# A change to a kernel

A Trainium2 kernel in raw Bass. Each change is traced through the code before it is run; then its result is given, and at the end why.

## The inputs

From the reference program:

~~~python
D_MODEL = 4096
BATCH = 1
SEQ = 256
DEPTH = 1
DEC_BATCH = 1
DEC_SEQ = 32
PAST_LEN = 128
CHUNK = 64
N_META = 16
EPS = 1e-6
V_HEAD = 128
QK_NOPE = 128
QK_ROPE = 64
Q_LORA = 1536
KV_LORA = 512
MLA_HEADS = (D_MODEL // 2) // V_HEAD
MLA_WIDTH = MLA_HEADS * V_HEAD
ATTN_SCALE = (QK_NOPE + QK_ROPE) ** -0.5
ROPE_THETA = 10000.0
Q_BLOCK = 128
ML_DV = 512
ML_DQK = 256
ML_HEADS = (D_MODEL // 2) // ML_DV
ML_WIDTH = ML_HEADS * ML_DV
ML_BLOCK = 16
D_MIX = MLA_WIDTH + ML_WIDTH
OFF_CQ = 0
OFF_CKV = OFF_CQ + Q_LORA
OFF_KPE = OFF_CKV + KV_LORA
OFF_MQ = OFF_KPE + QK_ROPE
OFF_MK = OFF_MQ + ML_HEADS * ML_DQK
OFF_MV = OFF_MK + ML_HEADS * ML_DQK
OFF_MO = OFF_MV + ML_WIDTH
OFF_MI = OFF_MO + ML_WIDTH
OFF_MF = OFF_MI + ML_HEADS
OFF_ZA = OFF_MF + ML_HEADS
OFF_ZB = OFF_ZA + MLA_WIDTH
IN_COLS = OFF_ZB + ML_WIDTH
kernel_name = 'hymba_mla_mlstm_streaming_step'
_drawn_inputs = setup_inputs
def setup_inputs(seed: int = 0) -> dict:
    key = jax.random.key(seed)
    ks = jax.random.split(key, 24)
    nrm = lambda k, shape, s=1.0: s * jax.random.normal(k, shape, jnp.float32)
    gain = lambda k, shape: 1.0 + 0.02 * jax.random.normal(k, shape, jnp.float32)
    return {
        'x_prompt': nrm(ks[0], (BATCH, SEQ, D_MODEL)),
        'x_sample': nrm(ks[1], (DEC_BATCH, DEC_SEQ, D_MODEL)),
        'cache_ckv': nrm(ks[2], (DEC_BATCH, PAST_LEN, KV_LORA)),
        'cache_kpe': nrm(ks[3], (DEC_BATCH, PAST_LEN, QK_ROPE)),
        'state_C': nrm(ks[4], (DEC_BATCH, ML_HEADS, ML_DQK, ML_DV), 0.1),
        'state_n': nrm(ks[5], (DEC_BATCH, ML_HEADS, ML_DQK), 0.5),
        'state_m': nrm(ks[6], (DEC_BATCH, ML_HEADS)),
        'meta_tokens': nrm(ks[7], (N_META, D_MODEL)),
        'norm_gain': gain(ks[8], (D_MODEL,)),
        'w_in': nrm(ks[9], (D_MODEL, IN_COLS), D_MODEL ** -0.5),
        'b_igate': nrm(ks[10], (ML_HEADS,), 0.1),
        'b_fgate': 3.0 + nrm(ks[11], (ML_HEADS,), 0.1),
        'q_a_norm': gain(ks[12], (Q_LORA,)),
        'w_q_up': nrm(ks[13], (Q_LORA, MLA_HEADS * (QK_NOPE + QK_ROPE)), Q_LORA ** -0.5),
        'q_nope_norm': gain(ks[14], (QK_NOPE,)),
        'q_rope_norm': gain(ks[15], (QK_ROPE,)),
        'kv_a_norm': gain(ks[16], (KV_LORA,)),
        'k_rope_norm': gain(ks[17], (QK_ROPE,)),
        'w_kv_up': nrm(ks[18], (KV_LORA, MLA_HEADS * (QK_NOPE + V_HEAD)), KV_LORA ** -0.5),
        'k_nope_norm': gain(ks[19], (QK_NOPE,)),
        'ml_out_norm': gain(ks[20], (ML_HEADS, ML_DV)),
        'w_out': nrm(ks[21], (D_MIX, D_MODEL), D_MIX ** -0.5),
    }
def setup_inputs(seed=0):
    import zlib
    import numpy as np
    out = dict(_drawn_inputs(seed))
    spreads = {}
    factors = {'q_a_norm': 8.0,
     'q_nope_norm': 8.0,
     'q_rope_norm': 8.0,
     'kv_a_norm': 2.787,
     'k_rope_norm': 2.83,
     'k_nope_norm': 8.0,
     'ml_out_norm': 8.0}
    for name, (base, spread) in spreads.items():
        noise = np.random.default_rng([zlib.crc32(name.encode()), seed]).standard_normal(out[name].shape)
        drawn = base * np.exp(spread * noise) if base else spread * noise
        out[name] = __import__('jax').numpy.asarray(drawn.astype(out[name].dtype))
    for name, factor in factors.items():
        out[name] = (out[name] * factor).astype(out[name].dtype)
    return out
~~~

## The kernel

This version passes the check below. Parts that the changes do not touch are left out, as marked.

~~~python
from contextlib import ExitStack
import concourse.bass as bass
import numpy as np
from concourse import mybir
D_MODEL = 4096
SEQ, DEC, PAST, N_META = 256, 32, 128, 16
KV_LORA, Q_LORA, ROPE = 512, 1536, 64
MLA_HEADS, NOPE, V_HEAD = 16, 128, 128
ML_HEADS, DQK, DV = 4, 256, 512
OFF_CQ = 0
OFF_CKV = OFF_CQ + Q_LORA
OFF_KPE = OFF_CKV + KV_LORA
# ... lines 13 to 72 left out
PHASES = [
# ... lines 74 to 80 left out
    ("step", 7, (2, 2, 2, 1, 3, 5, 4, 3)),
# ... lines 82 to 100 left out
def use(phase, bank, nth=0, i=0):
    before, uses = BASE[phase]
# ... lines 103 to 140 left out
    for (c0, _), s, (at, width) in zip(TOK, ML_KEYS, MLW):
        q = NT - width + np.arange(width)
        same = (s[:, None] < C_SAMPLE) == (q[None, :] < C_SAMPLE)
# ... lines 144 to 151 left out
    for at, name in ((G_X, "norm_gain"), (G_QA, "q_a_norm"), (G_KVA, "kv_a_norm"), (G_MLO, "ml_out_norm"),
                     (G_QN, "q_nope_norm"), (G_KN, "k_nope_norm"), (G_N0, "state_n")):
        rows = np.asarray(inputs[name]).reshape(-1, P)
        t[:, at:at + len(rows)] = rows.T
    for at, name in ((G_QR, "q_rope_norm"), (G_KR, "k_rope_norm")):
# ... lines 157 to 159 left out
def hymba_step(nc, x_prompt, x_sample, cache_ckv, cache_kpe, state_C, state_n, state_m, meta, norm_gain,
# ... lines 161 to 167 left out
    with ctx:
# ... lines 169 to 336 left out
        cq_sqh, cq_sql, q_sqh, q_sql, k_sqh, k_sql = (sem(n) for n in (
            "cq_square_hi", "cq_square_lo", "q_square_hi", "q_square_lo", "k_square_hi", "k_square_lo"))
        q_sq, q_rs, q_fin = (sem(n) for n in ("q_squares", "q_rstd", "q_normed"))
        k_sq, k_rs, k_fin = (sem(n) for n in ("k_squares", "k_rstd", "k_normed"))
# ... lines 341 to 375 left out
        def _(sp):
# ... lines 377 to 472 left out
            def step_rows(n):
                def between(m):
                    if m == 3:
                        turn_rows("step", n - 2, n - 1)
# ... lines 477 to 497 left out
            def ml(b0, h):
                for n in range(KT // 2):
# ... lines 500 to 503 left out
                    if h == 0 and n == 3:
                        turn_rows("step", 6, 7)
# ... lines 506 to 568 left out
        def landed(before, local, extra=0, dmas=1):
# ... lines 570 to 586 left out
        def steps(n, now, after, hooks=lambda k: None):
# ... lines 588 to 599 left out
        def _(act):
# ... lines 601 to 640 left out
                    done, (t, q) = k // 2, divmod(k // 2, SQ_PARTS)
                    n, w = X_TOK[t][1], D_MODEL // SQ_PARTS
                    for b in range(len(X_BLOCKS)):
                        if done == 0:
                            act.wait_ge(x_in[b], 16 * X_PIECES[b])
                    if done == 0:
                        act.wait_ge(eps_set, 2)
                    else:
                        act.wait_ge(xsq, done)
                    nc.scalar.activation(junk[0:n, :], xt[0:n, t, q * w:q * w + w], ACT.Square,
                                         accum_out=xss[0:n, SQ_PARTS * t + q:SQ_PARTS * t + q + 1]).then_inc(xsq, 1)
            def row_rstd(k):
                if k == 12:
                    act.wait_ge(free[4], use("rms", 4) + 1)
                    nc.scalar.activation(rB[:, :], vB[:, :], ACT.Ln).then_inc(rln, 1)
                    act.wait_ge(rln, 1)
                    nc.scalar.activation(rB[:, :], rB[:, :], ACT.Exp, scale=-0.5).then_inc(rB_d, 1)
            steps(KT, cq_units(1), cq_units(2), x_squares)
            cq_evict(1)
            steps(KT, cq_units(2), cq_units(3), row_rstd)
            cq_evict(2)
            def ckv_hooks(k):
                if 1 <= k < 1 + KQ:
                    t = k - 1
                    act.wait_ge(free[1], use("ckv", 1))
                    act.wait_ge(free[3], use("ckv", 3))
                    if t >= 2:
                        act.wait_ge(cq_ssm, t - 1)
                    nc.scalar.activation(cqsh[:, t % 2, :], cqraw[:, t, :], ACT.Square).then_inc(cq_sqh, 1)
                if k == 16:
                    act.wait_ge(free[4], use("ckv", 4) + 1)
                    nc.scalar.activation(rs3[:, 0, :], rs3[:, 0, :], ACT.Ln).then_inc(cq_rs, 1)
                    act.wait_ge(cq_rs, 1)
                    nc.scalar.activation(rs3[:, 0, :], rs3[:, 0, :], ACT.Exp, scale=-0.5).then_inc(cq_rs, 1)
                if 18 <= k < 18 + KQ:
                    t = k - 18
                    act.wait_ge(cq_n, t + 1)
                    nc.scalar.copy(cqhi[:, t, :], cqraw[:, t, :]).then_inc(cq_hi, 1)
            def narrow_units(k):
                unit(U_NAR + k, k, landed(T_NAR, k, 0, 2), 288)
            def pair_units(n):
                def split(k):
                    unit(U_PAIR + n * PAIR_UNITS + k, k, landed(T_PAIR, k, n * pair_turns), 384 if k < KQ else 512)
                return split
            steps(KT, lambda k: unit(U_CKV + k, k, landed(T_CKV, k)), narrow_units, ckv_hooks)
            def rstd(dst, src, scale, bank_no, used, done):
                act.wait_ge(full[bank_no], used + 1)
                nc.scalar.activation(dst, src, ACT.Ln, scale=scale, bias=epsc[:, :]).then_inc(free[bank_no], 1)
                act.wait_ge(free[bank_no], used + 1)
                nc.scalar.activation(dst, dst, ACT.Exp, scale=-0.5).then_inc(done, 1)
            def latent_norm(k):
                if k == 4:
                    rstd(rs2[:, 0, 0:NT], bank[5][:, 0:NT], 1.0 / KV_LORA, 5, use("latent", 5), ck_rs)
                if k == 6:
                    act.wait_ge(full[4], use("latent", 4) + 1)
                    nc.scalar.copy(ckhi[:, :, NT:NKV], bank[4][:, :].rearrange("p (t n) -> p t n", t=KC))\
                      .then_inc(ck_hi, 1)
                if k == 7:
                    for t in range(KC):
                        act.wait_ge(ck_n, t + 1)
                        nc.scalar.copy(ckhi[:, t, 0:NT], ckvf[:, t, :]).then_inc(ck_hi, 1)
            steps(NAR_UNITS, narrow_units, pair_units(0), latent_norm)
            def q_rstd(phase, i, n):
                for t in range(3):
                    b = 4 + t
                    nth = (0, 0, 0)[t] if phase == "bulk0" else (2, 4, 3)[t]
                    rstd(rs3[:, t, :], bank[b][:, 0:NQ], 1.0 / (NOPE if t < 2 else ROPE), b,
                         use(phase, b, nth, i), q_rs)
            def q_square_hi(phase, i, n):
                if n == 0:
                    act.wait_ge(ck_n, KC)
                    act.wait_ge(kp_n, 1)
                else:
                    act.wait_ge(k_fin, 4 * n)
                for t in range(3):
                    act.wait_ge(free[t], use(phase, t, 0, i) + 1)
                    src = qn[:, t, :] if t < 2 else qp[:, :]
                    nc.scalar.activation(qsh[:, t, :], src, ACT.Square).then_inc(q_sqh, 1)
            def k_square_hi(phase, i, n, t):
                b = (3, 0)[t]
# ... lines 721 to 729 stand in the diff
                    act.wait_ge(free[6], use("latent", 6, 2) + 1)
                    act.dma_start(ckv_p[0, 256:272, :], orow[0:TAIL, 0:512]).then_inc(ck_tail_out, 16)
                    act.dma_start(ckv_s[0, :, :], orow[TAIL:48, 0:512]).then_inc(ck_tail_out, 16)
                    q_square_hi("bulk0", 0, 0)
                if k == 7:
                    rstd(rs2[:, 1, 0:NT], bank[6][:, 0:NT], 1.0 / ROPE, 6, use("latent", 6, 1), kp_rs)
                if k == 14:
                    q_rstd("bulk0", 0, 0)
                if k == 9:
                    for t, b in ((0, 4), (1, 5)):
                        act.wait_ge(full[b], use("latent", b, 1) + 1)
                        nc.scalar.copy(orow[:, 512 * t:512 * t + 512], bank[b][:, :]).then_inc(free[b], 1)
                    act.wait_ge(free[4], use("latent", 4, 1) + 1)
                    act.dma_start(ckv_p[0, 0:128, :], orow[:, 0:512]).then_inc(ck_out, 16)
                    act.wait_ge(free[5], use("latent", 5, 1) + 1)
                    act.dma_start(ckv_p[0, 128:256, :], orow[:, 512:1024]).then_inc(ck_out, 16)
            steps(PAIR_UNITS, pair_units(0), pair_units(1), latent)
            act.wait_ge(ck_out, 32)
            act.wait_ge(ck_tail_out, 32)
            pair_end("bulk0", 0, 0)
            def k_rstd(phase, i, j):
                for t in range(2):
                    b = 6 + t
                    if t == 0:
                        act.wait_ge(q_fin, 2 * j + 2)
                        act.wait_ge(qp_fin, 2 * j + 2)
                    rstd(rs2[:, t, :], bank[b][:, 0:NKV], 1.0 / NOPE, b, use(phase, b, 0, i), k_rs)
            def exps(phase, i, j, h):
                hh = 2 * j + h
                if not (isinstance(j, int) and j == 0 and h == 0):
                    act.wait_ge(full[7], use(phase, 7, h, i) + 1)
                for t, (b, c0, n) in enumerate(((4, 0, P), (4, 144, P), (5, 0, DEC))):
                    act.wait_ge(mx, 3 * hh + (2, 2, 3)[t])
                    at, w = PROB[t]
                    nc.scalar.activation(prob[0:n, at:at + w], bank[b][0:n, c0:c0 + w], ACT.Exp,
                                         bias=nmax[0:n, t:t + 1], accum_out=psum_[0:n, t:t + 1])\
                      .then_inc((ex, free[4], free[5])[t], 1)
            def pt_main(phase, i, j, h):
                hh = 2 * j + h
                act.wait_ge(full[6], use(phase, 6, 1 + h, i) + 1)
                nc.scalar.copy(probT[:, 0:320], bank[6][:, 0:320]).then_inc(free[6], 1)
            def attn_evict(phase, i, j, h):
                act.wait_ge(full[5], use(phase, 5, 2 + h, i) + 1)
                nc.scalar.copy(attnT[:, ds(2 * j + h, 1), :], bank[5][:, 0:NQ]).then_inc(free[5], 1)
            def attention(phase, i, j):
                def hooks(k):
                    if k == 2:
                        k_rstd(phase, i, j)
                    if k == 6:
                        exps(phase, i, j, 0)
                    if k == 10:
                        pt_main(phase, i, j, 0)
                        exps(phase, i, j, 1)
                    if k == 12:
                        if phase == "step":
                            q_square_hi(phase, i, j + 1)
                        attn_evict(phase, i, j, 0)
                        pt_main(phase, i, j, 1)
                    if k == 13:
                        attn_evict(phase, i, j, 1)
                    if k == 15 and phase == "step":
                        q_rstd(phase, i, j + 1)
                return hooks
            def big_units(u, before, extra=0, dmas=1):
                return lambda k: unit(u + k, k, landed(before, k, extra, dmas))
            act.wait_ge(prob_zero, 1)
            for j in range(0, 6):
                steps(PAIR_UNITS, pair_units(j + 1), pair_units(j + 2), attention("step", j, j))
                pair_end("step", j, j + 1)
            steps(PAIR_UNITS, pair_units(7), big_units(U_ML, T_ML, 0, 2), attention("step", 6, 6))
            pair_end("step", 6, 7)
            steps(KT, big_units(U_ML, T_ML, 0, 2), big_units(U_ML + KT, T_ML, 2 * turns), attention("ml0qk", 0, 7))
            def qk_evict(phase, i, h):
                for ct in (0, 2):
                    act.wait_ge(full[ct], use(phase, ct, 0, i) + 1)
                    if ct == 0:
                        nc.scalar.copy(mqT[:, 0, N_META:NT], bank[0][:, N_META:NT]).then_inc(free[0], 1)
                    else:
                        nc.scalar.mul(mkT[:, 0, :], bank[2][:, 0:NT], DQK ** -0.5).then_inc(free[2], 1)
            def mv_evict(phase, nth, i, h):
# ... lines 810 to 933 left out
        def _(dve):
# ... lines 935 to 1066 left out
            def q_norm(phase, i, n):
                if phase == "bulk0":
                    dve.wait_ge(kp_out, 48)
                    dve.wait_ge(gsc_d, 4)
                dve.wait_ge(rot_in, 64 * (n + 1))
                stt(rope2[:, 0:NQ], qrot[:, :], gsc[:, 2:3], c("turn"), ALU.mult, ALU.mult).then_inc(qp_s, 1)
                stt(rope1[:, 0:NQ], qp[:, :], gsc[:, 1:2], cosT[:, N_META:NT], ALU.mult, ALU.mult).then_inc(qp_c, 1)
            def q_square_lo(n):
                for t in range(3):
                    dve.wait_ge(q_sq, 3 * n + t + 1)
                    dve.wait_ge(q_sqh, 3 * n + t + 1)
                    tt(qsl[:, t, :], sq3[:, t, :], qsh[:, t, :].bitcast(f32), ALU.subtract).then_inc(q_sql, 1)
            def k_square_lo(n):
                for t in range(2):
                    dve.wait_ge(k_sq, 2 * n + t + 1)
                    dve.wait_ge(k_sqh, 2 * n + t + 1)
                    tt(ksl[:, t, :], sq2[:, t, :], ksh[t].bitcast(f32), ALU.subtract).then_inc(k_sql, 1)
            def q_scale(n):
                for t in range(2):
                    dve.wait_ge(q_rs, 3 * n + t + 1)
                    stt(qn[:, t, :], qn[:, t, :], gsc[:, 0:1], rs3[:, t, :], ALU.mult, ALU.mult).then_inc(q_fin, 1)
            def k_evict(phase, i, n, t):
                b = (3, 0)[t]
                dve.wait_ge(full[b], use(phase, b, (0, 1)[t], i) + 1)
                nc.vector.tensor_copy(kn[:, t, 0:NKV], bank[b][:, 0:NKV]).then_inc(free[b], 1)
            def v_evict(phase, i, n):
                dve.wait_ge(full[1], use(phase, 1, 1, i) + 1)
                nc.vector.tensor_copy(vt[:, 0:2, :], bank[1][:, :].rearrange("p (a c) -> p a c", a=2)).then_inc(free[1], 1)
            def first_pair(k):
                latent(k)
                if k == KQ:
                    q_square_lo(0)
                if k == KQ - 1:
                    q_evict("bulk0", 0, 0)
                    dve.wait_ge(full[6], use("latent", 6, 2) + 1)
                    dve.wait_ge(ck_out, 32)
                    nc.vector.tensor_copy(orow[0:48, 0:512], bank[6][0:48, :]).then_inc(free[6], 1)
            steps(PAIR_UNITS, pair_units(0), pair_units(1), first_pair)
            for t in range(2):
                k_evict("bulk0", 0, 0, t)
            dve.wait_ge(ck_tail_out, 32)
            v_evict("bulk0", 0, 0)
            q_norm("bulk0", 0, 0)
            k_square_lo(0)
            def k_norm(j, t):
                dve.wait_ge(k_rs, 2 * j + t + 1)
                stt(kn[:, t, NKV:NKX], kn[:, t, 0:N_META], G[:, G_KN:G_KN + 1], rs2[:, t, 0:N_META],
                    ALU.mult, ALU.mult).then_inc(k_fin, 1)
                dve.wait_ge(k_fin, 4 * j + 2 * t + 1)
                stt(kn[:, t, 0:NKV], kn[:, t, 0:NKV], G[:, G_KN:G_KN + 1], rs2[:, t, :], ALU.mult, ALU.mult)\
                    .then_inc(k_fin, 1)
            def maxima(phase, i, j, h):
                dve.wait_ge(full[4], use(phase, 4, h, i) + 1)
                nc.vector.tensor_reduce(nmax[:, 0:1], bank[4][:, 0:144], AX.X, ALU.max, negate=True).then_inc(mx, 1)
                nc.vector.tensor_reduce(nmax[:, 1:2], bank[4][:, 144:416], AX.X, ALU.max, negate=True).then_inc(mx, 1)
                dve.wait_ge(full[5], use(phase, 5, h, i) + 1)
                nc.vector.tensor_reduce(nmax[0:DEC, 2:3], bank[5][0:DEC, 0:192], AX.X, ALU.max, negate=True)\
                    .then_inc(mx, 1)
            def inverse(phase, i, j, h):
                dve.wait_ge(ex, 2 * j + h + 1)
                dve.wait_ge(free[4], use(phase, 4, h, i) + 1)
                dve.wait_ge(free[5], use(phase, 5, h, i) + 1)
                nc.vector.reciprocal(pinv[:, 0:2], psum_[:, 0:2]).then_inc(inv_d, 1)
                nc.vector.reciprocal(pinv[0:DEC, 2:3], psum_[0:DEC, 2:3]).then_inc(inv_d, 1)
            def pt_minor(phase, i, j, h):
                dve.wait_ge(full[7], use(phase, 7, 1 + h, i) + 1)
                nc.vector.tensor_copy(probT[:, 320:512], bank[7][:, 64:256]).then_inc(pt_d, 1)
                nc.vector.tensor_copy(probT[0:48, 512:608], bank[7][0:48, 320:416]).then_inc(free[7], 1)
            def attention(phase, i, j):
                def hooks(k):
                    if k == 1:
                        q_scale(j)
                    if k in (2, 3):
                        k_norm(j, k - 2)
                    if k == 5:
                        maxima(phase, i, j, 0)
                    if k == 6:
                        inverse(phase, i, j, 0)
                    if k == 8:
                        maxima(phase, i, j, 1)
                    if k == 10:
                        pt_minor(phase, i, j, 0)
                        inverse(phase, i, j, 1)
                    if k == KQ - 1 and phase == "step":
                        q_evict(phase, i, j + 1)
                    if k == 12:
# ... lines 1153 to 1164 stand in the diff
            for j in range(0, 6):
                steps(PAIR_UNITS, pair_units(j + 1), pair_units(j + 2), attention("step", j, j))
                pair_end(j, j + 1)
            steps(PAIR_UNITS, pair_units(7), big_units(U_ML), attention("step", 6, 6))
            pair_end(6, 7)
            steps(KT, big_units(U_ML), big_units(U_ML + KT), attention("ml0qk", 0, 7))
            def qk_evict(phase, i, h):
                for ct in (1, 3):
                    dve.wait_ge(full[ct], use(phase, ct, 0, i) + 1)
                    if ct == 1:
                        tt(mqT[:, 1, N_META:NT], bank[1][:, N_META:NT], rB[:, N_META:NT], ALU.mult).then_inc(free[1], 1)
                    else:
                        stt(mkT[:, 1, :], bank[3][:, 0:NT], DQK ** -0.5, rB[:, :], ALU.mult, ALU.mult).then_inc(free[3], 1)
            def qk_scale(phase, i, h):
                dve.wait_ge(free[0], use(phase, 0, 0, i) + 1)
                tt(mqT[:, 0, N_META:NT], mqT[:, 0, N_META:NT], rB[:, N_META:NT], ALU.mult).then_inc(ml_r, 1)
                dve.wait_ge(free[2], use(phase, 2, 0, i) + 1)
                tt(mkT[:, 0, :], mkT[:, 0, :], rB[:, :], ALU.mult).then_inc(ml_r, 1)
            def mv_evict(phase, nth, i, h):
                for ct in (1, 3):
                    dve.wait_ge(full[ct], use(phase, ct, nth, i) + 1)
                    tt(mvT[:, ct, :], bank[ct][:, 0:NT], rB[:, :], ALU.mult).then_inc(free[ct], 1)
            def mv_scale(phase, nth, i, h):
                for ct in (0, 2):
                    dve.wait_ge(free[ct], use(phase, ct, nth, i) + 1)
                    tt(mvT[:, ct, :], mvT[:, ct, :], rB[:, :], ALU.mult).then_inc(ml_r, 1)
            qk_evict("ml0qk", 0, 0)
            R = rows
            def scan(dst, data, a, b, init, op, other):
                return nc.vector.tensor_tensor_scan(dst[:, a:b], data[:, a:b], other[:, a:b], init, op[0], op[1])
            def row_hooks(k):
                if k == 1:
                    qk_scale("ml0qk", 0, 0)
                if k == 3:
                    dve.wait_ge(gb_in, 48)
                    dve.wait_ge(full[4], use("rows", 4) + 1)
                    ts_(R["ig"][:, 0:NT], bank[4][0:ML_HEADS, 0:NT], gate_b[:, 0:1], None, ALU.add).then_inc(free[4], 1)
                    dve.wait_ge(full[5], use("rows", 5) + 1)
                    ts_(R["xf"][:, 0:NT], bank[5][0:ML_HEADS, 0:NT], gate_b[:, 1:2], None, ALU.add).then_inc(free[5], 1)
                    nc.vector.memset(rows_["crow"][:, :], 0.0).then_inc(r_v, 1)
                if k == 5:
                    dve.wait_ge(free[5], use("rows", 5) + 1)
                    dve.wait_ge(r_l, 1)
                    stt(R["lf"][:, 0:NT], R["xf"][:, 0:NT], 0.0, R["mrow"][:, 0:NT], ALU.min, ALU.subtract)\
                        .then_inc(r_v, 1)
                    dve.wait_ge(r_v, 2)
                    scan(R["bsum"], R["lf"], 0, C_SAMPLE, 0.0, (ALU.add, ALU.add), R["crow"]).then_inc(r_v, 1)
                    scan(R["bsum"], R["lf"], C_SAMPLE, NT, 0.0, (ALU.add, ALU.add), R["crow"]).then_inc(r_v, 1)
                if k == 6:
                    dve.wait_ge(r_v, 4)
                    tt(R["crow"][:, 0:NT], R["ig"][:, 0:NT], R["bsum"][:, 0:NT], ALU.subtract).then_inc(r_v, 1)
                    dve.wait_ge(r_v, 5)
                    scan(R["Mrow"], R["crow"], 0, C_SAMPLE, 0.0, (ALU.max, ALU.max), R["crow"]).then_inc(r_v, 1)
                    scan(R["Mrow"], R["crow"], C_SAMPLE, NT, gate_b[:, 2:3], (ALU.max, ALU.max), R["crow"])\
                        .then_inc(r_v, 1)
                    nc.vector.tensor_copy(R["Mrow"][:, NT:NT + 1], gate_b[:, 2:3]).then_inc(r_v, 1)
                if k == 7:
                    dve.wait_ge(r_v, 8)
                    tt(R["mrow"][:, 0:NT], R["bsum"][:, 0:NT], R["Mrow"][:, 0:NT], ALU.add).then_inc(r_v, 1)
                    nc.vector.memset(ccol[:, :, :], 0.0).then_inc(r_v, 1)
                    nc.vector.memset(emcol[:, :, :], 1.0).then_inc(r_v, 1)
                    nc.vector.memset(dsb[:, :], 1.0).then_inc(r_v, 1)
                    nc.vector.memset(hss[:, :], 1.0).then_inc(r_v, 1)
                    nc.vector.memset(qw[:, :, :], 0.0).then_inc(qw_z, 1)
                    dve.wait_ge(ml_zero, ML_ZERO)
                if k == 13:
                    dve.wait_ge(r_v, 13)
                    dve.wait_ge(full[6], use("rows", 6) + 1)
                    for t in range(3):
                        nc.vector.tensor_copy(ccol[:, t, :], bank[6][:, 4 * t:4 * t + 4])\
                            .then_inc(free[6] if t == 2 else r_c, 1)
            steps(KT, big_units(U_ML + KT), big_units(U_ML + 2 * KT), row_hooks)
            mv_evict("ml0v", 0, 0, 0)
            def mlstm(phase, i, h):
                first = isinstance(h, int) and h == 0
                def hooks(k):
                    if k == 1:
                        if h:
                            mv_scale("ml", 1, h - 1, h)
                        else:
# ... lines 1245 to 1413 left out
        def _(pe):
# ... lines 1415 to 1655 left out
            def attention(phase, i, j):
                def hooks(k):
# ... lines 1658 to 1671 left out
                    if k == 14 and phase == "step":
# ... lines 1673 to 1680 left out
            for j in range(0, 7):
                q_units(j + 1, "step", j, attention("step", j, j))
                kv_units(j + 1, "step", j, attention("step", j, j))
# ... lines 1684 to 1794 left out
                        for d in range(2):
                            b = 5 + d
                            fill(phase, b, 3 + d, i)
                            for t in range(2):
                                mm3(bank[b][:, :], kwh[:, t, P * d:P * d + P], kwl[:, t, P * d:P * d + P],
                                    vth[:, t, :], vtl[:, t, :], t == 0, False)
                            mm(bank[b][:, :], kwh[:, 2, P * d:P * d + P], vth[:, 2, :], start=False, stop=False)
                            mm(bank[b][:, :], kwh[:, 2, P * d:P * d + P], vtl[:, 2, :], start=False, stop=True)\
                                .then_inc(full[b], 1)
                    if k == 28:
                        for d in range(2):
                            b = 5 + d
                            fill(phase, b, 4 + d, i)
                            mm(bank[b][:, :], kwh[:, 3, P * d:P * d + P], vth[:, 2, :], start=True, stop=False)
                            mm(bank[b][:, :], kwh[:, 3, P * d:P * d + P], vtl[:, 2, :], start=False, stop=True)\
                                .then_inc(full[b], 1)
                    if k == 27:
                        pe.wait_ge(kws_d, 2 * h + 2)
                        fill(phase, 7, 4, i)
                        for t, w, at in ((0, kwh, 0), (0, kwl, 0), (1, kwh, 0), (1, kwl, 0), (2, kwh, 0), (3, kwh, DQK)):
                            ins = mm(bank[7][0:WIDE, at:at + DQK], ones_r[:, 0:WIDE], w[:, t, :],
                                     start=t == 0 and w is kwh, stop=t > 1, skip_group_check=True)
                        ins.then_inc(full[7], 1)
                return hooks
            def qk_ready(h):
                for b in range(4):
                    pe.wait_ge(free[b], use("ml0v", b) + 1 + 2 * h)
                pe.wait_ge(ml_r, 4 * h + 2)
            pe.wait_ge(ml_zero, ML_ZERO)
            for h in range(0, 3):
                group(U_ML + 2 * KT + h * (2 * KT), "ml", 0, h, 0, mlstm("ml", h, h), queries=2)
                group(U_ML + 3 * KT + h * (2 * KT), "ml", 1, h, 0)
            group(U_GATE, "gate0", 0, 0, N_META, mlstm("gate0", 0, 3))
            for g in range(0, 5):
                group(U_GATE + KT + g * (2 * KT), "gates", 0, g, N_META, b0=4)
                group(U_GATE + 2 * KT + g * (2 * KT), "gates", 0, g, N_META)
            group(U_GATE + 11 * KT, "gate11", 0, 0, N_META, b0=4)
            for g in range(0, 8):
                phase, b0, nth = y_banks(g)
                group(U_OUT + g * KT, phase, 0, nth, N_META, a_hi=mhi, a_lo=mlo, mixed=True, b0=b0,
                      ready=None if g else mix_lo, last=Y_LAST if g == 7 else 0)
        @block.gpsimd
        def _(pool):
            tt, ts_ = nc.gpsimd.tensor_tensor, nc.gpsimd.tensor_scalar
            def apart():
                pool.sem_inc(passed_pool, 1)
            pool.wait_ge(xsq, 3 * SQ_PARTS)
            for h in range(2):
                nc.gpsimd.memset(kpe2[h][:, :], 0.0).then_inc(rope_zero, 1)
                nc.gpsimd.memset(qpm[h][:, :], 0.0).then_inc(rope_zero, 1)
            for ct in range(4):
                pool.wait_ge(free[ct], use("ckv", ct))
            for t in range(KQ):
                if t >= 3:
                    pool.wait_ge(cq_ssm, t - 2)
                tt(sq3[:, t % 3, :], cqraw[:, t, :], cqraw[:, t, :], ALU.mult).then_inc(cq_sq, 1)
            for ct in range(4):
                pool.wait_ge(free[ct], use("narrow", ct) if ct else use("ckv", 0) + 1)
            pool.wait_ge(full[4], use("ckv", 4) + 1)
            for t in range(KC):
                if t >= 2:
                    pool.wait_ge(ck_ssm, t - 1)
                tt(sq2[:, t % 2, 0:NT], ckvf[:, t, :], ckvf[:, t, :], ALU.mult).then_inc(ck_sq, 1)
            pool.wait_ge(free[6], use("latent", 6) + 1)
            pool.wait_ge(full[5], use("latent", 5) + 1)
            tt(sqk0, kpr, kpr, ALU.mult).then_inc(kp_sq, 1)
            pool.wait_ge(kp_c, 1)
            pool.wait_ge(free[7], use("latent", 7, 1) + 1)
            tt(rope1[:, :], rope1[:, :], rope2[:, :], ALU.add).then_inc(kp_a, 1)
            pool.wait_ge(kp_a, 1)
            pool.wait_ge(kp_rs, 1)
            tt(kpe_n, rope1[:, :], rs2[:, 1, 0:NT], ALU.mult).then_inc(kp_n, 1)
            def q_square(phase, i, n):
                for t in range(3):
                    pool.wait_ge(free[t], use(phase, t, 0, i) + 1)
                    src = qn[:, t, :] if t < 2 else qp[:, :]
                    tt(sq3[:, t, :], src, src, ALU.mult).then_inc(q_sq, 1)
            def k_square(phase, i, n):
                for t, b in ((0, 3), (1, 0)):
                    pool.wait_ge(free[b], use(phase, b, (0, 1)[t], i) + 1)
# ... lines 1875 to 1885 stand in the diff
                    tt(qpm[h][s, 0:NQ], rope1[s, 0:NQ], rs3[s, 2, :], ALU.mult).then_inc(qp_fin, 1)
            def norm_probs(phase, i, j, h):
                for t, (at, w) in enumerate(PROB):
                    if t != 1:
                        pool.wait_ge(inv_d, 4 * j + 2 * h + 1 + t // 2)
                    n = DEC if t == 2 else P
                    ts_(prob[0:n, at:at + w], prob[0:n, at:at + w], pinv[0:n, t:t + 1], None, ALU.mult).then_inc(pn, 1)
            q_square("bulk0", 0, 0)
# ... lines 1894 to 1904 stand in the diff
            norm_probs("ml0qk", 0, 7, 1)
            for h in range(2):
                pool.wait_ge(free[5], use("ml0qk", 5, 2 + h) + 1)
            for pad in (rows_["mrow"][:, :], Mh[:, :], E[:, 512:464 + WIDE]):
                nc.gpsimd.memset(pad, 0.0).then_inc(ml_zero, 1)
            ts_(vtl[:, 2, :], con[:, 0:512], 0.0, None, ALU.mult).then_inc(ml_zero, 1)
            pool.wait_ge(r_v, 5)
            nc.gpsimd.tensor_copy(rows_["crow"][0:ML_HEADS, NT:NT + 64], rows_["crow"][0:ML_HEADS, LAST:NT])\
                .then_inc(dup_d, 1)
            pool.wait_ge(mask_in, 16)
            def mlstm(h):
                pool.wait_ge(ml_r, 4 * h + 2)
                pool.wait_ge(free[3], use("ml", 3, 0, h - 1) + 1 if h else use("ml0qk", 3) + 1)
                nc.gpsimd.tensor_copy(mkD[:, :, NT:NT + 64], mkT[:, :, LAST:NT]).then_inc(dup_d, 1)
                pool.wait_ge(ml_r, 4 * h + 4)
                for b in (1, 3):
                    pool.wait_ge(free[b], use("ml", b, 1, h - 1) + 1 if h else use("ml0v", b) + 1)
                nc.gpsimd.tensor_copy(mvD[:, :, NT:NT + 64], mvT[:, :, LAST:NT]).then_inc(dup_d, 1)
                pool.wait_ge(e_x, h + 1)
                tt(E[:, 0:512], E[:, 0:512], mask[:, :], ALU.mult).then_inc(e_m, 1)
            for h in range(0, ML_HEADS):
                mlstm(h)
            def apply(g, dst, at, src):
                for ct in range(4):
                    if src is sg:
                        pool.wait_ge(sg_d, 4 * g + ct + 1)
                    else:
                        pool.wait_ge(gt_d, 4 * (g if g < 4 else g - 4) + ct + 1)
                    tt(dst[:, ds(at + ct, 1), :], dst[:, ds(at + ct, 1), :], src[:, ct:ct + 1, :], ALU.mult)\
                        .then_inc(gm_d, 1)
            apply(0, attnT, 0, gt)
            apply(1, attnT, 4, gt)
            apply(2, attnT, 8, gt)
            apply(3, attnT, 12, gt)
            apply(4, hT, 0, sg)
            apply(5, hT, 4, sg)
            apply(6, hT, 8, sg)
            apply(7, hT, 12, sg)
            apply(8, hT, 0, gt)
            apply(9, hT, 4, gt)
            apply(10, hT, 8, gt)
            apply(11, hT, 12, gt)
_INS = ["x_prompt", "x_sample", "cache_ckv", "cache_kpe", "state_C", "state_n", "state_m", "meta_tokens",
        "norm_gain", "w_in", "b_igate", "b_fgate", "q_a_norm", "w_q_up", "q_nope_norm", "q_rope_norm",
        "kv_a_norm", "k_rope_norm", "w_kv_up", "k_nope_norm", "ml_out_norm", "w_out"]
_OUTS = [(1, SEQ, D_MODEL), (1, DEC, D_MODEL), (1, N_META + SEQ, KV_LORA), (1, N_META + SEQ, ROPE),
         (1, ML_HEADS, DQK, DV), (1, ML_HEADS, DQK), (1, ML_HEADS), (1, DEC, KV_LORA), (1, DEC, ROPE),
         (1, ML_HEADS, DQK, DV), (1, ML_HEADS, DQK), (1, ML_HEADS)]
def kernel(**inputs):
    import concourse.bacc as bacc
    from concourse.bass_utils import run_bass_kernel_spmd
    nc = bacc.Bacc("TRN2", target_bir_lowering=False, num_devices=1, dynamic_dma_scratch_size=SCRATCH)
    arrays, args = {}, []
    table, mask, barred = shape_constants(inputs)
    for name, a in [(n, inputs[n]) for n in _INS] + [("shape_table", table), ("mlstm_mask", mask),
                                                 ("barred_keys", barred)]:
        a = np.ascontiguousarray(a)
        arrays[f"in_{name}_dram"] = a
        args.append(nc.dram_tensor(f"in_{name}_dram", a.shape, mybir.dt.from_np(a.dtype),
                                   kind="ExternalInput").ap())
    for i, shape in enumerate(_OUTS):
        args.append(nc.dram_tensor(f"out_{i}_dram", shape, mybir.dt.float32, kind="ExternalOutput").ap())
    hymba_step(nc, *args)
    r = run_bass_kernel_spmd(nc, [arrays], core_ids=[0])
    return tuple(r.results[0][f"out_{i}_dram"] for i in range(len(_OUTS)))
~~~

## The check

Each version is built for the chip and then run in the instruction-level simulator with its race detector on. The run must end, and the outputs must be finite and agree with the reference within bounds. A version can fail by a data race, a semaphore race, a deadlock, NaN or inf, wrong values, a read of memory that it has not written, or a refusal by the build. The simulator fills memory that was never written with NaN and refuses most reads of bytes that still belong to an earlier tile.

## Change 1, to the kernel above

~~~diff
--- before.py
+++ after.py
@@ -721,9 +721,9 @@
                 act.wait_ge(free[b], use(phase, b, (0, 1)[t], i) + 1)
                 nc.scalar.activation(ksh[t], kn[:, t, 0:NKV], ACT.Square).then_inc(k_sqh, 1)
             def pair_end(phase, i, n):
-                k_square_hi(phase, i, n, 0)
                 act.wait_ge(full[2], use(phase, 2, 1, i) + 1)
                 nc.scalar.copy(vt[:, 2:4, :], bank[2][:, :].rearrange("p (a c) -> p a c", a=2)).then_inc(free[2], 1)
+                k_square_hi(phase, i, n, 0)
                 k_square_hi(phase, i, n, 1)
             def latent(k):
                 if k == 12:
@@ -1153,12 +1153,13 @@
                         if phase == "step":
                             q_square_lo(j + 1)
                         pt_minor(phase, i, j, 1)
+                    if k == 14 and phase == "step":
+                        q_norm(phase, i, j + 1)
                 return hooks
             def pair_end(i, n):
                 for t in range(2):
                     k_evict("step", i, n, t)
                 v_evict("step", i, n)
-                q_norm("step", i, n)
                 k_square_lo(n)
             def big_units(u):
                 return lambda k: unit(u + k, k)
@@ -1875,11 +1876,13 @@
                     for q in range(3):
                         pool.wait_ge(full[4 + q], use(phase, 4 + q, (0 if phase == "bulk0" else (2, 4, 3)[q]), i) + 1)
                     tt(sq2[:, t, :], kn[:, t, 0:NKV], kn[:, t, 0:NKV], ALU.mult).then_inc(k_sq, 1)
-            def q_turn(phase, i, n):
+            def q_add(n):
                 pool.wait_ge(qp_c, n + 1)
                 pool.wait_ge(qp_s, n + 1)
                 tt(rope1[:, 0:NQ], rope1[:, 0:NQ], rope2[:, 0:NQ], ALU.add).then_inc(qp_a, 1)
+            def q_turn(phase, i, n):
                 pool.wait_ge(qp_a, n + 1)
+                pool.wait_ge(k_sq, 2 * n + 2)
                 pool.wait_ge(q_rs, 3 * n + 3)
                 for h in range(2):
                     s = slice(64 * h, 64 * h + 64)
@@ -1894,11 +1897,13 @@
             nc.gpsimd.memset(probT[:, 512:608], 0.0).then_inc(pt_zero, 1)
             nc.gpsimd.memset(prob[:, :], 0.0).then_inc(prob_zero, 1)
             k_square("bulk0", 0, 0)
+            q_add(0)
             q_turn("bulk0", 0, 0)
             for j in range(0, 7):
                 norm_probs("step", j, j, 0)
                 norm_probs("step", j, j, 1)
                 q_square("step", j, j + 1)
+                q_add(j + 1)
                 k_square("step", j, j + 1)
                 q_turn("step", j, j + 1)
             norm_probs("ml0qk", 0, 7, 0)
~~~

### Trace

1. The hunks in order.
 - ACT `pair_end`: the bank 2 copy into `vt[:, 2:4, :]` (free[2]) now precedes `k_square_hi(..., 0)` (free[3] wait, `ksh[0]`, `k_sqh`).
 - DVE: `q_norm` leaves `pair_end` and runs in attention hook k == 14, phase "step". It touches `rope1`, `rope2`, `qp`, `qrot`, `rot_in`, `qp_s` and `qp_c`.
 - Pool: `q_turn` splits. `q_add` holds the qp_c/qp_s waits and the add, and `q_turn` gains `wait_ge(k_sq, 2 * n + 2)`.
 - Pool calls: `q_add(0)` comes after `k_square("bulk0")`, but `q_add(j + 1)` comes before `k_square("step", j, j + 1)`.

2. ACT swap: can the copy wait for something behind the delayed square? The copy waits for `full[2]`, use 1, which is PE's V product. The square-sum matmuls that need `k_sqh` consume K results. The deciding PE lines of `kv_units` are left out. `k_square_hi(…, 1)` already followed this copy and reads K from bank 0, so the copy was never last. Nothing printed makes V wait on `k_sqh`.

3. Did the copy rely on the square's free[3] wait to protect `vt`? The earlier readers of `vt` are the attention products. `attn_evict(phase, i, j, 1)` at k == 13 waits `full[5]`, use 3, on ACT itself, and that precedes `pair_end`. For bulk0, ACT waits `ck_out` 32 and `ck_tail_out` 32 first. That order stands.

4. Counts of `q_norm`. Before: bulk0 n=0, then `pair_end(j, j + 1)` for j=0..5 and `pair_end(6, 7)`, so n=1..7. After: bulk0 n=0, then `attention("step", j, j)` for j=0..6, so n=1..7. The "ml0qk" trip skips it. `rot_in` targets run 64, 128, ..., 512, unchanged. qp_c and qp_s reach 8 as before, and `q_add` waits 1..8.

5. Is `qp` complete when hook 14 reads it? DVE writes it in `q_evict` at k = KQ-1 = 11. The Trainium skill's VectorE page says that a same-engine read after write is not safe by queue order. At k == 12, `q_square_lo(j + 1)` waits `q_sq` up to 3n+3, and Pool raised that only after `wait_ge(free[t], use(phase, t, 0, i) + 1)` for t=2. The eviction is therefore complete through Pool. `qrot` is covered by `rot_in`.

6. Does `q_norm(j+1)` overwrite `rope1` while `q_turn(j)` still reads it? For j=0 the reads finish at qp_fin = 2, and for j=6 at 14. ACT `k_rstd` waits `qp_fin, 2 * j + 2` before raising `k_rs`, and DVE `k_norm` at k = 2 and 3 waits `k_rs`. Hook 14 is later on the same queue, so both `q_add(j)` and `q_turn(j)` are finished. The old write of `rope2` has the same protection.

7. Could `rope1` share bytes with `prob` or `probT`, both live at k = 14? The allocations are left out. Pool memsets `prob` and columns 512:608 of `probT` in the bulk0 passage, before `q_turn("bulk0", 0, 0)`, while `q_norm("bulk0")` may already have written `rope1`. The passing version could not share `rope1` with `prob` or with those columns; for the rest of `probT` the printed lines do not decide.

8. Pool order for n=1: `q_square`, then `q_add(1)` waiting qp_c 2, then `k_square`. Can hook 14 wait on a later Pool instruction? Hook 14 needs `rot_in` only, and the waits before it concern `q_square` and `norm_probs`, both earlier on Pool. `norm_probs(j, 1)` needs `inverse` at k == 10. No cycle arises. `k_square` then waits for `k_evict` and `full[4..6]`, and DVE reaches `k_evict` without any Pool result from `k_square`. `k_square_lo` comes after both evictions.

9. Who still learns from qp_fin that the squares are done? ACT `k_rstd` does, before `rs2` is rewritten and `kn` is scaled. `q_add` no longer follows `k_square`, but the new wait `k_sq` ≥ 2n+2 (2, 4, ..., 16) keeps the multiplies of `q_turn` behind both squares. Each target equals two increments per pair, so it can be met. `rs3[:, 2]` is still guarded by `q_rs` 3n+3.

10. Can `rot_in` arrive at k = 14? SP issues `turn_rows("step", n - 2, n - 1)` at m == 3 of the next pair's rows, and `turn_rows("step", 6, 7)` at n == 3 of `ml`. SP must get that far into the next weights while DVE stands at unit 14 instead of past 15. That depends on the staging depth and on the lookahead in `steps`, both left out. A shallow ring would deadlock. The printed lines show no such cycle: `q_evict` at k = 11 has already released `qp`, and `steps` takes `after` units as well, so DVE splits ahead of its hook.

11. Weighing: no certain fault appears. The riskiest new access is the early write of `rope1`, closed by `act.wait_ge(qp_fin, 2 * j + 2)` through `k_rs`. The main remaining risk is a deadlock at `rot_in`, whose deciding lines are not printed. The forecast is a pass.

Verdict before the run: it passes the check (chance of passing: 69 in 100).

### Result

The version passed the check. It also gave the right result on a Trainium2 chip.

## Why change 1 passed

A near version failed with a data race:

~~~text
RaceCondition: Serialization hazard (Pool instruction with Q7 core 4 reading SBUF partitions 64-79 then Pool instruction with Q7 core 0 reading SBUF partitions 64-79): the earlier instruction is Pool instruction #50 and engine Pool is only synchronized with Pool instructions through #48 when the current instruction issues; two Q7 cores both reading, or both writing, the same 16 SBUF partitions at the same time can corrupt data and hang the Pool engine (seen on trn2 hardware). Make the Pool engine wait for the earlier instruction's completion before it issues the current one.
Earlier instruction:
[cut]
~~~

From that version to this one:

~~~diff
--- before.py
+++ after.py
@@ -1883,4 +1883,5 @@
             def q_turn(phase, i, n):
                 pool.wait_ge(qp_a, n + 1)
+                pool.wait_ge(k_sq, 2 * n + 2)
                 pool.wait_ge(q_rs, 3 * n + 3)
                 for h in range(2):
~~~

The riskiest place is the new Pool order: `q_add(j + 1)` now comes before `k_square("step", j, j + 1)`. `q_turn` then runs on slices `64 * h` to `64 * h + 64`. For h = 1 the operands start at partition 64, so Q7 core 0 handles 64-79. In a square of `kn[:, t, 0:NKV]`, which starts at partition 0, core 4 handles those partitions.

Before the change the add was issued after `k_square`. Its `pool.wait_ge(qp_a, n + 1)` therefore also placed Pool behind both squares. With the add moved ahead, `qp_a` covers nothing later than the add, and the printed `q_rs` wait counts the q rstd work, not the k squares. The line `pool.wait_ge(k_sq, 2 * n + 2)` restores the order. Each `k_square` raises `k_sq` twice, so the targets 2, 4, ..., 16 mean that all squares so far have completed.

The near version lacks only that line. Its message has core 4 and then core 0 reading 64-79, with Pool synchronized only through #48 when the earlier instruction is #50. Likely #50 is the second square, #48 is the add, and the current instruction is the h = 1 multiply. The rule about two cores on the same partitions comes from the message. For bulk0, `q_add(0)` still follows `k_square`, so `qp_a` suffices there.

The trace in hindsight. Step 9 reached the deciding line and counted it correctly (2, 4, ..., 16), but for another reason: it tied the wait to what ACT `k_rstd` learns through `qp_fin` before `rs2` and `kn` are rewritten. The near run shows a hazard between Q7 cores inside Pool, which no step considers.

Step 2 says the second square "reads K from bank 0". The activation reads `kn[:, t, 0:NKV]` in SBUF, and bank 0 enters only through the `free[b]` wait.

Steps 2, 7 and 10 rested on left-out lines, and "DVE splits ahead of its hook" in step 10 is a guess about `steps`. The pass settles the `rot_in` deadlock doubt and the ACT swap for this version in the simulator, and the chip run gave the right result.

To carry over. When a Pool instruction whose completion wait stood between two others is moved earlier, check whether the remaining pair touches the same partitions from different start partitions, and whether another completion wait, such as `k_sq` here, now orders them.
